# A change to a kernel

A Trainium2 kernel in Tile for eight cores. Each change is traced through the code before it is run; then its result is given, and at the end why.

## The inputs

From the reference program:

~~~python
D_MODEL = 1024
BATCH = 1
SEQ = 256
DEPTH = 1
GRID_W = 64
CTX_LEN = 256
HEAD_DIM = 64
RWKV_WIDTH = D_MODEL
RWKV_HEADS = RWKV_WIDTH // HEAD_DIM
DECAY_LORA = 64
ICLR_LORA = 64
GATE_LORA = 128
GN_EPS = 64e-5
NORM_EPS = 1e-12
CONV_WIDTH = D_MODEL
CONV_GROUPS = CONV_WIDTH // HEAD_DIM
CONV_K = 3
N_EXPERTS = 32
TOP_K = 4
D_FF = D_MODEL
SWIGLU_LIMIT = 7.0
SWIGLU_ALPHA = 1.702
MOE_BLOCK = 256
RMS_EPS = 1e-6
K_OFF = 0
V_OFF = K_OFF + RWKV_WIDTH
DECAY_OFF = V_OFF + RWKV_WIDTH
ICLR_OFF = DECAY_OFF + 2 * DECAY_LORA
STATE_COLS = ICLR_OFF + 2 * ICLR_LORA
R_OFF = STATE_COLS
GLORA_OFF = R_OFF + RWKV_WIDTH
SHIFT_COLS = GLORA_OFF + GATE_LORA
CONV_OFF = SHIFT_COLS
GATE_OFF = CONV_OFF + 3 * CONV_WIDTH
N_IN = GATE_OFF + 2 * D_MODEL
kernel_name = 'hybrid_rwkv7_shortconv_moe_diffusion_block'
~~~

The reference program's inputs, by name, type and shape, before any split over the cores:

~~~text
x: bfloat16 [1, 256, 1024]
c: bfloat16 [1, 1024]
ctx: bfloat16 [1, 256, 1024]
c_ctx: bfloat16 [1024]
w_ada: bfloat16 [1, 1024, 6144]
b_ada: bfloat16 [1, 6144]
norm_pre_mix: bfloat16 [1, 1024]
norm_post_mix: bfloat16 [1, 1024]
norm_pre_ffn: bfloat16 [1, 1024]
norm_post_ffn: bfloat16 [1, 1024]
w_in: bfloat16 [1, 1024, 8576]
mu_shift: bfloat16 [1, 3456]
w0: bfloat16 [1, 2, 1024]
w_decay_up: bfloat16 [1, 2, 64, 1024]
a0: bfloat16 [1, 2, 1024]
w_iclr_up: bfloat16 [1, 2, 64, 1024]
k_k: bfloat16 [1, 1024]
k_a: bfloat16 [1, 1024]
r_k: bfloat16 [1, 16, 64]
w_gate_up: bfloat16 [1, 128, 1024]
ln_x_w: bfloat16 [1, 1024]
ln_x_b: bfloat16 [1, 1024]
conv_w: bfloat16 [1, 3, 1024]
w_out: bfloat16 [1, 1024, 1024]
w_router: bfloat16 [1, 1024, 32]
b_router: bfloat16 [1, 32]
w_exp_in: bfloat16 [1, 32, 1024, 2048]
b_exp_in: bfloat16 [1, 32, 2048]
w_exp_out: bfloat16 [1, 32, 1024, 1024]
b_exp_out: bfloat16 [1, 32, 1024]
~~~

## The kernel

This version passes the check below. Parts that the changes do not touch are left out, as marked.

~~~python
import contextlib
import math
import numpy as np
import concourse.bass as bass
import concourse.tile as tile
from concourse import mybir
BF = mybir.dt.bfloat16
F16 = mybir.dt.float16
F32 = mybir.dt.float32
OP = mybir.AluOpType
AF = mybir.ActivationFunctionType
GROUPS = [list(range(8))]
CEXP = 0.5 * math.exp(-0.5)
LN16 = math.log(16.0)
LN32 = math.log(32.0)
NSLOT = 128
NPRE = 10
NPRE2 = 8
def input_shard_spec():
    a = ("core_a", "core_b", "hbm")
    return {
        "w_ada": (None, None, a), "b_ada": (None, a),
        "w_decay_up": (None, None, None, a), "w_iclr_up": (None, None, None, a),
        "w0": (None, None, a), "a0": (None, None, a),
        "k_k": (None, a), "k_a": (None, a), "r_k": (None, a, None),
        "w_gate_up": (None, None, a), "ln_x_w": (None, a), "ln_x_b": (None, a),
        "conv_w": (None, None, a), "w_out": (None, a, None),
        "w_exp_in": (None, a, None, None), "b_exp_in": (None, a, None),
        "w_exp_out": (None, a, None, None), "b_exp_out": (None, a, None),
    }
def _const_table():
    p = np.arange(128)[:, None]
    f = np.arange(128)[None, :]
    same = (p // 32) == (f // 32)
    st16 = np.zeros((128, 128))
# ... lines 36 to 47 left out
def _sel_table():
    t = np.zeros((128, 8), np.float32)
    p = np.arange(128)
    for j in range(4):
        t[:, j] = p % 4 == j
    t[:, 4] = p % 2 == 0
    t[:, 5] = p % 2 == 1
    t[:, 6] = p < 64
    t[:, 7] = p >= 64
    return t
def kernel(tc, ins, outs):
    nc = tc.nc
    V, S, G, T, SY = nc.vector, nc.scalar, nc.gpsimd, nc.tensor, nc.sync
# ... lines 61 to 65 left out
    def cost(eng, o, fast=False):
        if not hasattr(o, "shape"):
            o = o.ap
        n = 1
        for v in o.shape[1:]:
            n *= v
        load[eng] += 0.04 + n * 0.00086 if eng == "S" else 0.06 + n * (0.0006 if fast else 0.00105)
    def tt(eng, o, a, b, op):
        if eng is V:
            cost("V", o, True)
        return eng.tensor_tensor(out=o, in0=a, in1=b, op=op)
    def ts(eng, o, a, s1, op0, s2=None, op1=None):
        if eng is V:
            cost("V", o, True)
        if op1 is None:
            return eng.tensor_scalar(out=o, in0=a, scalar1=s1, scalar2=None, op0=op0)
        return eng.tensor_scalar(out=o, in0=a, scalar1=s1, scalar2=s2, op0=op0, op1=op1)
    def stt(o, a, s, b, op0, op1):
        cost("V", o)
        return V.scalar_tensor_tensor(out=o, in0=a, scalar=s, in1=b, op0=op0, op1=op1)
    def act(o, i, f, **k):
        cost("S", o)
        return S.activation(o, i, f, **k)
    def mm(o, l, r, start=True, stop=True, **k):
        return T.matmul(o, l, r, start=start, stop=stop, **k)
    def evac(o, i, scale=None, eng=None):
        n = 1
        for v in o.shape[1:]:
            n *= v
        if eng == "S" or eng is None and load["S"] + n * 0.00086 <= load["V"] + n * 0.00105:
            cost("S", o)
            return S.activation(o, i, AF.Copy) if scale is None else act(o, i, AF.Copy, scale=scale)
        cost("V", o)
        return V.tensor_copy(o, i) if scale is None else V.tensor_scalar(out=o, in0=i, scalar1=scale, scalar2=None, op0=OP.mult)
    def after(a, b):
        tc.add_manual_dep(a.ins, b.ins.name, mybir.DependencyInfo(mybir.DependencyClass.NoSync, mybir.DependencyReason.DATA), reason="issue order")
    def rebalance():
        load["V"] = load["S"] = 0.0
    w1 = ins["w_exp_in"][0]
    w2 = ins["w_exp_out"][0]
    with tc.tile_pool(name="glob", bufs=1) as gp, tc.tile_pool(name="wexp", bufs=NPRE) as wp, contextlib.ExitStack() as octx:
        cst = gp.tile([128, 20, 128], F16, name="cst")
        ident = cst[:, C_ID, :]
        x2T = gp.tile([128, 8, 32], F32, name="x2T")
        g2n = gp.tile([128, 8], F32, name="g2n")
        h2all = gp.tile([128, 2, 1024], F16, name="h2all")
        gall = gp.tile([128, 2, 4], F32, name="gall")
        wchunks = {}
        def wsrc(e, part):
            if part < 4:
                fo = 1024 * (part % 2) + 512 * (part // 2)
                return w1[e, :, fo:fo + 512] if isinstance(e, int) else w1[e, :, fo:fo + 512].rearrange("o k f -> (o k) f")
            fo = 512 * (part - 4)
            return w2[e, :, fo:fo + 512] if isinstance(e, int) else w2[e, :, fo:fo + 512].rearrange("o k f -> (o k) f")
        def load_chunk(e, part, wp_=None):
            t = (wp_ or wp).tile([128, 8, 512], BF, name="wc", tag="wc")
            SY.dma_start(t[:], wsrc(e, part).rearrange("(k p) f -> p k f", p=128))
            wchunks[e, part] = t
        with contextlib.ExitStack() as mctx:
            mp = mctx.enter_context(tc.tile_pool(name="mix", bufs=1))
            pp = mctx.enter_context(tc.tile_pool(name="psm", bufs=8, space=bass.MemoryType.PSUM))
            mgc = tc.tile_pool(name="mixg", bufs=1, side="right")
            mgp = mgc.__enter__()
            mwc = tc.tile_pool(name="mixw", bufs=1)
            mw_ = mwc.__enter__()
            mac = tc.tile_pool(name="mixa", bufs=1)
            ma = mac.__enter__()
            def bank(dt=F32):
                return pp.tile([128, 512 if dt == F32 else 1024], dt, name="bk", tag="bk")
            prm = mp.tile([128, 128], BF, name="prm")
            rows = {}
            nrow = [0]
            def prow(key, ap, n, eng):
                rows[key] = nrow[0]
                eng.dma_start(prm[nrow[0]:nrow[0] + n, :], ap)
                nrow[0] += n
            r8 = lambda a: a.rearrange("(k p) -> k p", p=128)
            mu = ins["mu_shift"][0]
            blocks = [("k", 0, 1), ("v", 1024, 1), ("lwa", 2048, 0), ("r", 2304, 1),
                      ("lg", 3328, 0), ("gc", 4480, 1), ("xin", 5504, 1), ("ga", 6528, 1), ("gbr", 7552, 1), ("gb", 3456, 1)]
            wada = ma.tile([128, 8, 768], BF, name="wada", tag="big")
            xt = ma.tile([128, 4, 1024], BF, name="xt")
            xo = mp.tile([32, 1024], BF, name="xo")
            sel = mp.tile([128, 8], F32, name="sel")
            def load_ada(q):
                SY.dma_start(wada[:, 4 * q:4 * q + 4, :],
                             ins["w_ada"][0, 512 * q:512 * q + 512, :].rearrange("(k p) f -> p k f", p=128))
# ... lines 153 to 158 left out
            CC = nrow[0]
# ... lines 160 to 173 left out
            CA = nrow[0]
            wz = {}
            wv = ins["w_in"][0].rearrange("(k p) f -> p k f", p=128)
            wdu = ma.tile([128, 128], BF, name="wdu")
            wiu = ma.tile([128, 128], BF, name="wiu")
            wgu = ma.tile([128, 128], BF, name="wgu")
            def load_z(nm):
                _, off, sh = [b for b in blocks if b[0] == nm][0]
                w = 256 if nm == "lwa" else 128
                t = wz[nm] if nm in wz else (mgp if nm in ("gc", "xin", "ga", "gbr", "gb") else ma).tile([128, 8, w], BF, name="wz_" + nm)
                SY.dma_start(t[:], wv[:, :, bass.ds(off + pid * 128, 128)] if sh else wv[:, :, off:off + w])
                wz[nm] = t
            load_z("k")
            idb = mp.tile([128, 128], BF, name="idb")
            V.tensor_copy(idb[:], ident)
            pc = mp.tile([128, 128], F32, name="pc")
            def col(key, k=0, n=1):
                return pc[:, rows[key] + k:rows[key] + k + n]
            def pcols(a, b):
                pt = bank(BF)
                T.transpose(pt[:, :b], prm[:b, :], idb[:b, :b])
                V.tensor_copy(pc[:, a:b], pt[:, a:b])
            pcols(0, CC)
            sil = ma.tile([128, 8, 2], F16, name="sil")
            tnh = ma.tile([128, 16], F32, name="tnh")
            act(tnh[:], pc[:, :16], AF.Tanh, scale=0.5)
            for s_ in range(2):
                stt(sil[:, :, s_], tnh[:, 8 * s_:8 * s_ + 8], 1.0, pc[:, 8 * s_:8 * s_ + 8], OP.add, OP.mult)
            psm = bank()
            for i in range(6):
                for k in range(8):
                    mm(psm[:, 2 * i:2 * i + 2], wada[:, k, 128 * i:128 * i + 128], sil[:, k, :], k == 0, k == 7)
            modm = ma.tile([128, 6, 2], F32, name="modm")
            ts(V, modm[:], psm[:, :12].rearrange("p (i s) -> p i s", s=2), 0.5, OP.mult)
            tt(V, modm[:], modm[:], col("bada", 0, 6).unsqueeze(2).to_broadcast([128, 6, 2]), OP.add)
            moda = gp.tile([128, 8, 12], F32, name="moda")
# ... lines 210 to 213 left out
            gate_t = ma.tile([128, 8, 256], BF, name="wz_lwa")
# ... lines 215 to 221 left out
            SY.dma_start(cst[:, 1:, :], ctab[:, 1:, :])
            for nm in ("lg", "gc", "xin", "ga", "gbr", "gb"):
                load_z(nm)
            prow("r_k", ins["r_k"][0].flatten().unsqueeze(0), 1, G)
# ... lines 226 to 232 left out
            NR = nrow[0]
            for c in range(2):
                SY.dma_start(xo[16 * c:16 * c + 16, :], ins["x"][0, bass.ds(pid * 16 + 128 * c, 16), :])
            wo = mp.tile([128, 1024], BF, name="wo")
            SY.dma_start(wo[:], ins["w_out"][0])
            wr = mp.tile([128, 8, 32], BF, name="wr")
            G.dma_start(wr[:], ins["w_router"][0].rearrange("(k p) e -> p k e", p=128))
            br = mp.tile([1, 32], BF, name="br")
# ... lines 241 to 244 left out
            gs = mp.tile([128, 8, 2], F32, name="gs")
            for s_ in range(2):
                gs_inst = stt(gs[:, :, s_], mall[:, 8:16, s_], 1.0, col("npm", 0, 8), OP.add, OP.mult)
            nhalf = mp.tile([128, 8], F32, name="nhalf")
            V.memset(nhalf[:], -0.5)
            ss = mp.tile([128, 4], F32, name="ss")
            junk = ma.tile([128, 1024], F16, name="junk")
            rst = mp.tile([128, 4], F32, name="rst")
            dg = ma.tile([128, 4, 128], F16, name="dg")
            bx = ma.tile([128, 2, 6], F32, name="bx")
            ba = ma.tile([128, 2], F32, name="ba")
# ... lines 256 to 270 left out
            hTx = mgp.tile([128, 8, 256], F16, name="hTx")
            hTc = ma.tile([128, 8, 256], F16, name="hTc")
# ... lines 273 to 278 left out
            def zblock(nm, n, w0=0):
                ps = bank()
                sk = dict(skip_group_check=True)
                for k in range(8):
                    if n == 512:
                        mm(ps[:, :256], wz[nm][:, k, w0:w0 + 128], hTc[:, k, :], k == 0, False, **sk)
                    mm(ps[:, n - 256:n], wz[nm][:, k, w0:w0 + 128], hTx[:, k, :], k == 0 and n == 256, k == 7, **sk)
                return ps
            Dm = {}
            def shift_mats(nm, eng):
                n = 256 if nm in ("r", "lg") else 512
                D = ma.tile([128, 7, 128], F16, name="D_" + nm)
                msc = ma.tile([128, 7], F32, name="msc_" + nm)
                m_ = ts(eng, msc[:, 0:6], sel[:, 0:6], col("mu_" + nm), OP.mult)
                after(m_, gs_inst if eng is V else last_pow)
                if eng is V:
                    after(m_, last_dg)
# ... lines 296 to 303 left out
            def zraw(nm, n, w0=0, key=None):
                ps = zblock(nm, n, w0)
                z16 = ma.tile([128, 512], F16, name="z16", tag="z16", bufs=3)
                evac(z16[:, :n], ps[:, :n])
                return z16, n, key or nm
            def shift(zz):
                z16, n, nm = zz
                D = Dm[nm]
# ... lines 312 to 325 left out
            hw0 = mp.tile([128, 4], F32, name="hw0")
            ts(V, hw0[:, 0:2], col("w0", 0, 2), 0.5, OP.mult)
            ts(V, hw0[:, 2:4], col("a0", 0, 2), 0.5, OP.mult)
            cka = mp.tile([128, 1], F32, name="cka")
            ts(V, cka[:], col("k_a"), -1.0, OP.mult, 2.0, OP.add)
            bls = mp.tile([128, 2], F32, name="bls")
            V.memset(bls[:, 0:1], -LN16)
            V.memset(bls[:, 1:2], -LN32)
            b16 = mp.tile([128, 1], F32, name="b16")
            V.memset(b16[:], LN16)
            smask = ma.tile([128, 512], F32, name="smask")
# ... lines 337 to 339 left out
            for d in range(2):
                dl = ma.tile([128, 16], F32, name=f"dl{d}")
# ... lines 342 to 344 left out
            k16 = mw_.tile([128, 512], F16, name="k16")
            v16 = mw_.tile([128, 512], F16, name="v16")
            r16 = mw_.tile([128, 256], F16, name="r16")
            la16 = ma.tile([128, 512], F16, name="la16")
            tl16 = ma.tile([128, 512], F16, name="tl16")
            sg16 = ma.tile([128, 256], F16, name="sg16")
            sel2 = sel[:, 6:8]
            scr = ma.tile([128, 6, 512], F32, name="scr", tag="big")
            ep = mp.tile([128, 2, 16], F32, name="ep")
            At, Bt, Kt, Rt, kd2, ex, tas = [], [], [], [], [], [], []
            dcs = {}
            def decay_a(d):
# ... lines 357 to 361 left out
                C = scr[:, 2 + d, :]
# ... lines 363 to 365 left out
                mc = ma.tile([128, 16], F32, name=f"mc{d}")
                lc = ma.tile([128, 16], F32, name=f"lc{d}")
# ... lines 368 to 374 left out
                if d == 0:
                    tt(G, dl[:, 0:15], mc[:, 1:16], lc[:, 0:15], OP.add)
                else:
                    tt(G, dl[:, 1:8], lc[:, 0:7], mc[:, 1:8], OP.add)
                    tt(G, dl[:, 9:16], lc[:, 8:15], mc[:, 9:16], OP.add)
                    tt(G, dl[:, 0:1], lc[:, 15:16], mc[:, 0:1], OP.add)
                dcs[d] = C, Dx
            def decay_b(d):
                C, Dx = dcs[d]
                eA = ma.tile([128, 512], F16, name=f"eA{d}")
                eB = ma.tile([128, 512], F16, name=f"eB{d}")
                eR = ma.tile([128, 256], F16, name=f"eR{d}")
                if d == 0:
                    act(eB[:], C, AF.Exp, scale=-1.0, bias=bls[:, 1:2])
                    act(eA[:], Dx, AF.Exp)
                    act(eR[:], C[:, 256:], AF.Exp, bias=bls[:, 0:1])
                else:
                    act(eB[:], Dx, AF.Exp, bias=bls[:, 1:2])
                    act(eA[:], C, AF.Exp, scale=-1.0)
# ... lines 394 to 396 left out
            def iclr(d):
                pa = bank()
                mm(pa[:], wiu[64 * d:64 * d + 64, :], la16[64 * d:64 * d + 64, :])
                ta = ma.tile([128, 512], F16, name=f"ta{d}")
                act(ta[:], pa[:], AF.Tanh, scale=0.5, bias=hw0[:, 2 + d:3 + d])
                kd = mw_.tile([128, 512], F16, name=f"kd{d}")
                act(kd[:], ta[:], AF.Identity, scale=col("k_a"), bias=cka[:])
                tt(V, kd[:], kd[:], k16[:], OP.mult)
                tas.append(ta)
                kd2.append(kd)
# ... lines 407 to 414 left out
            ksq = ma.tile([128, 512], F32, name="ksq")
            act(ksq[:], psk[:], AF.Square, scale=col("k_k"))
            evac(k16[:], psk[:], eng="S")
            kq = ma.tile([128, 512], F16, name="kq")
# ... lines 419 to 424 left out
            kn = mw_.tile([128, 8], F32, name="kn")
# ... lines 426 to 435 left out
            kne = ma.tile([128, 8, 64], F16, name="kne")
# ... lines 437 to 440 left out
            kk16 = mw_.tile([128, 512], F16, name="kk16")
# ... lines 442 to 444 left out
            for d in range(2):
                eA, eB, eR = ex[d]
                at = mw_.tile([128, 512], F16, name=f"at{d}")
                bt = mw_.tile([128, 512], F16, name=f"bt{d}")
                kt = mw_.tile([128, 512], F16, name=f"kt{d}")
                rt = mw_.tile([128, 256], F16, name=f"rt{d}")
# ... lines 451 to 461 left out
            g1n = mp.tile([128, 8], F32, name="g1n")
            tt(V, g1n[:], mall[:, 16:24, 0], col("npo", 0, 8), OP.mult)
            gs2 = mp.tile([128, 8], F32, name="gs2")
            stt(gs2[:], mall[:, 32:40, 0], 1.0, col("npf", 0, 8), OP.add, OP.mult)
            tt(V, g2n[:], mall[:, 40:48, 0], col("nqf", 0, 8), OP.mult)
            sh2 = mall[:, 24:32, 0]
            raw = {}
            psg = bank()
            mm(psg[:, :256], wgu[:], sg16[:])
            gg = mw_.tile([128, 256], F16, name="gg")
            evac(gg[:], psg[:, :256], eng="S")
            for nm in ("gc", "xin", "gb", "ga", "gbr"):
                raw[nm] = mw_.tile([128, 256], F16, name="raw_" + nm)
            def gate_block(nm):
                psl = zblock(nm, 256)
                if nm in ("ga", "gbr"):
                    act(raw[nm][:], psl[:, :256], AF.Tanh, scale=0.5)
                else:
                    evac(raw[nm][:], psl[:, :256], eng="S")
            epsc = gp.tile([128, 2], F32, name="epsc")
            G.memset(epsc[:, 0:1], 1e-6)
            G.memset(epsc[:, 1:2], 64e-5 / 256)
            dum = gp.tile([128, 2], F32, name="dum")
# ... lines 485 to 492 left out
            cv = mw_.tile([128, 256], F16, name="cv")
            bvl = raw["ga"]
            rb = raw["xin"]
            rkc = mp.tile([128, 1], F32, name="rkc")
            def branch_a():
                u16 = raw["gc"]
                tt(V, u16[:], u16[:], raw["xin"][:], OP.mult)
                ts(V, cv[:], u16[:], col("conv", 1), OP.mult)
                stt(cv[:, 1:], u16[:, :255], col("conv", 0), cv[:, 1:], OP.mult, OP.add)
            def branch_b():
                u16 = raw["gc"]
                stt(cv[:, :255], u16[:, 1:], col("conv", 2), cv[:, :255], OP.mult, OP.add)
                tt(V, cv[:], raw["gb"][:], cv[:], OP.mult)
                stt(cv[:], raw["gbr"][:], 1.0, cv[:], OP.add, OP.mult)
            def branch_c():
                stt(gg[:], raw["ga"][:], 1.0, gg[:], OP.add, OP.mult)
                ts(V, rkc[:], col("r_k"), 0.25, OP.mult)
                tt(V, rb[:], kd2[0][:, 256:], kd2[1][:, 256:], OP.add)
                stt(rb[:], rb[:], rkc[:], r16[:], OP.mult, OP.mult)
            def branch_d():
                psb = bank()
                mm(psb[:, :256], cst[:, C_BLK, :], rb[:])
                tt(V, bvl[:], psb[:, :256], v16[:, 256:], OP.mult)
                stt(bvl[:], bvl[:], col("ln_x_b"), gg[:], OP.add, OP.mult)
                tt(V, cv[:], cv[:], bvl[:], OP.add)
                ts(V, gg[:], gg[:], col("ln_x_w"), OP.mult)
            mac.__exit__(None, None, None)
            mkc = tc.tile_pool(name="mixk", bufs=1, reuse_waits="tile")
            mk_ = mkc.__enter__()
            mbc = tc.tile_pool(name="mixb", bufs=1, reuse_waits="tile")
            mb_ = mbc.__enter__()
            RHS = mk_.tile([128, 2, 2, 4, 128], F16, name="RHS")
            Btok = mk_.tile([128, 2, 4, 128], F16, name="Btok")
            Ktok = mk_.tile([128, 2, 4, 128], F16, name="Ktok")
            Vtok = mk_.tile([128, 4, 128], F16, name="Vtok")
            def tok_v():
                pv = bank(F16)
                for i in range(4):
                    T.transpose(pv[:, 128 * i:128 * i + 128], v16[:, 128 * i:128 * i + 128], ident)
                evac(Vtok[:].rearrange("p i c -> p (i c)"), pv[:, :512], eng="S")
            def tok(d, which):
                src = (At, Bt, Kt)[which][d]
                pv = bank(F16)
                for i in range(4):
                    T.transpose(pv[:, 128 * i:128 * i + 128], src[:, 128 * i:128 * i + 128], ident)
                if which == 0:
                    evac(RHS[:, :, d, :, 0:64], pv[:, :512].rearrange("p (i h c) -> p h i c", i=4, h=2), eng="S")
                else:
                    evac((None, Btok, Ktok)[which][:, d, :, :].rearrange("p i c -> p (i c)"), pv[:, :512], eng="S")
            rebalance()
            nWZ = mk_.tile([128, 2, 2, 4, 128], F16, name="nWZ")
            PT = mk_.tile([128, 2, 2, 2, 128], F16, name="PT")
            QT = mk_.tile([128, 2, 2, 2, 128], F16, name="QT")
            GT = mk_.tile([128, 2, 2, 128], F16, name="GT")
            M16 = mk_.tile([128, 2, 16, 64], F16, name="M16")
            N16 = mk_.tile([128, 2, 16, 64], F16, name="N16")
            S0 = mk_.tile([128, 2, 16, 64], F16, name="S0")
            I4 = ident.unsqueeze(1).to_broadcast([128, 4, 128])
            sk = dict(skip_group_check=True)
            def cm(c0, flip=False):
                m_ = cst[:, c0 + 1:c0 - 1:-1, :] if flip else cst[:, c0:c0 + 2, :]
                return m_.unsqueeze(2).to_broadcast([128, 2, 2, 128])
            def masked(o, ps, c0, flip=False, eng=V):
                return tt(eng, o, ps, cm(c0, flip), OP.mult)
            def v4(ps):
                return ps[:].rearrange("p (d i c) -> p d i c", d=2, i=2)
            def qn(ap4):
                return ap4.rearrange("p d i c -> p (d i c)")
            def q4(t, q):
                return t[:, q // 2, q % 2, :]
            units = {}
            def tl4(nm, ph, h, bufs=1):
                return mb_.tile([128, 2, 2, 128], F16, name=f"{nm}{h}{ph}", tag=f"{nm}{h}{ph}", bufs=bufs)
            def unit_a(ph, h):
                hs = slice(64 * h, 64 * h + 64)
                psA = bank()
                for q in range(4):
                    d, ii = q // 2, q % 2
                    sl = slice(128 * (2 * ph + ii), 128 * (2 * ph + ii) + 128)
                    mm(psA[:, 128 * q:128 * q + 128], At[d][hs, sl], Bt[d][hs, sl])
                Lm = tl4("Lm", ph, h)
                masked(Lm[:], v4(psA), C_STR)
                X1 = tl4("E", ph, h)
                masked(X1[:], Lm[:], C_OFF)
                ofs = []
                for lv in range(4):
                    of = tl4(f"of{lv}", ph, h)
                    if lv == 0:
                        masked(of[:], Lm[:], C_OFF + 2)
                    ofs.append(of)
                X = tl4("X", ph, h, 2)
                tt(G, X[:].rearrange("p d i c -> p (d i) c"), X1[:].rearrange("p d i c -> p (d i) c"), I4, OP.add)
                units.setdefault(ph, {})[h] = [Lm, X1, X, None, ofs]
            def unit_of(ph, h, lv):
                masked(units[ph][h][4][lv][:], units[ph][h][0][:], C_OFF + 2 + 2 * lv, eng=G)
            def unit_t(ph, h):
                u = units[ph][h]
                psT = bank(F16)
                for q in range(4):
                    T.transpose(psT[:, 128 * q:128 * q + 128], q4(u[1], q), ident)
                Y = tl4("Y", ph, h, 2)
                tt(V, Y[:].rearrange("p d i c -> p (d i) c"), psT[:, :512].rearrange("p (q c) -> p q c", q=4), I4, OP.add)
                u[3] = Y
            def unit_b(ph, h):
                hs = slice(64 * h, 64 * h + 64)
                psB = bank()
                for q in range(4):
                    d, ii = q // 2, q % 2
                    sl = slice(128 * (2 * ph + ii), 128 * (2 * ph + ii) + 128)
                    mm(psB[:, 128 * q:128 * q + 128], Kt[d][hs, sl], At[d][hs, sl])
                Bm = tl4("Bm", ph, h)
                masked(Bm[:], v4(psB), C_STR, flip=True)
                return Bm
            def unit_v(ph, h, Bm):
                hs = slice(64 * h, 64 * h + 64)
                psV = bank()
                for q in range(4):
                    mm(psV[:, 64 * q:64 * q + 64], q4(Bm, q), Vtok[:, 2 * ph + q % 2, hs])
                evac(RHS[:, h, :, 2 * ph:2 * ph + 2, 64:128], psV[:, :256].rearrange("p (d i c) -> p d i c", d=2, i=2))
            def level_e(ph, lv):
                for h in range(2):
                    u = units[ph][h]
                    psE = bank()
                    for q in range(4):
                        mm(psE[:, 128 * q:128 * q + 128], q4(u[4][lv], q), q4(u[3], q))
                    E = tl4("E", ph, h, 1)
                    tt(V, E[:].rearrange("p d i c -> p (d i) c"), psE[:].rearrange("p (q c) -> p q c", q=4), I4, OP.add)
                    u.append(E)
            def level_xy(ph, lv):
                for h in range(2):
                    u = units[ph][h]
                    E = u.pop()
                    X = u[2]
                    psY = bank()
                    for q in range(4):
                        mm(psY[:, 128 * q:128 * q + 128], q4(X, q), q4(E, q))
                    Yn = tl4("Y", ph, h, 2)
                    evac(qn(Yn[:]), psY[:])
                    if lv < 3:
                        psX = bank()
                        for q in range(4):
                            mm(psX[:, 128 * q:128 * q + 128], q4(E, q), q4(X, q))
                        Xn = tl4("X", ph, h, 2)
                        evac(qn(Xn[:]), psX[:])
                        u[2] = Xn
                    u[3] = Yn
            def apply_t(ph):
                for h in range(2):
                    Y = units[ph][h][3]
                    psW = bank()
                    for q in range(4):
                        mm(psW[:, 128 * q:128 * q + 128], q4(Y, q), RHS[:, h, q // 2, 2 * ph + q % 2, :])
                    evac(nWZ[:, h, :, 2 * ph:2 * ph + 2, :], psW[:].rearrange("p (d i c) -> p d i c", d=2, i=2), -1.0)
            def pq(h):
                hs = slice(64 * h, 64 * h + 64)
                psP, psQ = bank(), bank()
                for q in range(4):
                    d, ii = q // 2, q % 2
                    sl = slice(256 + 128 * ii, 384 + 128 * ii)
                    rs = slice(128 * ii, 128 * ii + 128)
                    mm(psP[:, 128 * q:128 * q + 128], Bt[d][hs, sl], Rt[d][hs, rs])
                    mm(psQ[:, 128 * q:128 * q + 128], Kt[d][hs, sl], Rt[d][hs, rs])
                masked(PT[:, h], v4(psP), C_INC)
                masked(QT[:, h], v4(psQ), C_INC)
            def chunk_mn(ph, j):
                js = slice(32 * j, 32 * j + 32)
                psM, psN = bank(), bank()
                mm(psM[:, :256].rearrange("p (q c) -> p q c", q=4), ident, cst[:, C_ST16, 0:64].unsqueeze(1).to_broadcast([128, 4, 64]), True, False, **sk)
                for h in range(2):
                    hs = slice(64 * h, 64 * h + 64)
                    for q in range(4):
                        d, i = q // 2, 2 * ph + q % 2
                        mm(psM[hs, 64 * q:64 * q + 64], nWZ[js, h, d, i, 0:64], Btok[js, d, i, hs], False, True, tile_position=(32 * j, 64 * h), **sk)
                        mm(psN[hs, 64 * q:64 * q + 64], Ktok[js, d, i, hs], Vtok[js, i, hs], True, False, tile_position=(32 * j, 64 * h))
                        mm(psN[hs, 64 * q:64 * q + 64], Btok[js, d, i, hs], nWZ[js, h, d, i, 64:128], False, True, tile_position=(32 * j, 64 * h))
                for t_, p_ in ((M16, psM), (N16, psN)):
                    tv = t_[:].rearrange("p d (i j) c -> p d i j c", j=4)
                    evac(tv[:, :, 2 * ph:2 * ph + 2, j, :], p_[:, :256].rearrange("p (d i c) -> p d i c", d=2, i=2))
            orders = [list(range(16)), list(range(7, -1, -1)) + list(range(15, 7, -1))]
            def chain(step):
                for d in range(2):
                    c, cn = orders[d][step], orders[d][step + 1]
                    if step == 0:
                        ts(V, S0[:, d, cn, :], N16[:, d, c, :], ep[:, d, c:c + 1], OP.mult)
                        continue
                    pS = bank()
                    mm(pS[:, :64], ident, N16[:, d, c, :], True, False, **sk)
                    for h in range(2):
                        hs = slice(64 * h, 64 * h + 64)
                        mm(pS[hs, :64], M16[hs, d, c, :], S0[hs, d, c, :], False, h == 1, tile_position=(64 * h, 64 * h), **sk)
                    if d == 0:
                        ts(V, S0[:, d, cn, :], pS[:, :64], ep[:, d, c:c + 1], OP.mult)
                    else:
                        act(S0[:, d, cn, :], pS[:, :64], AF.Copy, scale=ep[:, d, c:c + 1])
            def gt():
                psG = bank()
                for d in range(2):
                    mm(psG[:, 256 * d:256 * d + 256], ident, Rt[d][:], d == 0, False, **sk)
                for h in range(2):
                    hs = slice(64 * h, 64 * h + 64)
                    for q in range(4):
                        d, ii = q // 2, q % 2
                        mm(psG[hs, 128 * q:128 * q + 128], nWZ[:, h, d, 2 + ii, 0:64], PT[:, h, d, ii, :], False, True, **sk)
                evac(GT[:].rearrange("p d i c -> p (d i c)"), psG[:])
            for ph in range(2):
                for h in range(2):
                    unit_a(ph, h)
            for lv in range(1, 4):
                for ph in range(2):
                    for h in range(2):
                        unit_of(ph, h, lv)
            for ph in range(2):
                for h in range(2):
                    unit_t(ph, h)
            tok_v()
            level_e(0, 0)
            tok(0, 0)
            tok(1, 0)
            level_xy(0, 0)
            level_e(1, 0)
            gate_block("gc")
            level_e(0, 1)
            level_xy(1, 0)
            b0 = [unit_b(0, h) for h in range(2)]
            level_xy(0, 1)
            level_e(1, 1)
            for h in range(2):
                unit_v(0, h, b0[h])
            gate_block("xin")
            level_e(0, 2)
            level_xy(1, 1)
            tok(0, 1)
            tok(0, 2)
            level_xy(0, 2)
            level_e(1, 2)
            b1 = [unit_b(1, h) for h in range(2)]
            level_e(0, 3)
            level_xy(1, 2)
            tok(1, 1)
            tok(1, 2)
            for h in range(2):
                unit_v(1, h, b1[h])
            level_xy(0, 3)
            level_e(1, 3)
            gate_block("gb")
            apply_t(0)
            level_xy(1, 3)
            gate_block("ga")
            chunk_mn(0, 0)
            chunk_mn(0, 3)
            chain(0)
            apply_t(1)
            mbc.__exit__(None, None, None)
            gate_block("gbr")
            mgc.__exit__(None, None, None)
            act(dum[:, 0:1], raw["gbr"][:, 0:1], AF.Abs_reciprocal_sqrt)
            wp2 = octx.enter_context(tc.tile_pool(name="wexp2", bufs=NPRE2, side="right", reuse_waits="tile"))
            for e, p_ in order[NPRE:NPRE + NPRE2]:
                load_chunk(e, p_, wp2)
            chunk_mn(0, 1)
            chunk_mn(0, 2)
            chain(1)
            fill = [lambda: pq(0), lambda: chunk_mn(1, 0), lambda: chunk_mn(1, 3), lambda: pq(1), lambda: chunk_mn(1, 1), lambda: chunk_mn(1, 2)]
            for step in range(2, 8):
                chain(step)
                fill.pop(0)()
            py = [bank(), bank()]
            pyv = [p_[:, :128].rearrange("p (i c) -> p i c", i=2) for p_ in py]
            def y_intra(h, ii):
                hs = slice(64 * h, 64 * h + 64)
                for d in range(2):
                    mm(pyv[h][:, ii, :], QT[:, h, d, ii, :], Vtok[:, 2 + ii, hs], d == 0 and ii == 0, False, **sk)
                    mm(pyv[h][:, ii, :], PT[:, h, d, ii, :], nWZ[:, h, d, 2 + ii, 64:128], False, False, **sk)
            def y_state(step):
                for d in range(2):
                    c = orders[d][step] - 8
                    ii, j = c // 4, c % 4
                    for h in range(2):
                        hs = slice(64 * h, 64 * h + 64)
                        mm(pyv[h][32 * j:32 * j + 32, ii, :], GT[hs, d, ii, 32 * j:32 * j + 32], S0[hs, d, 8 + c, :],
                           False, step == 15 and d == 1, tile_position=(64 * h, 32 * j), **sk)
            fill = [gt, lambda: (y_intra(0, 0), y_intra(0, 1), branch_a()), lambda: (y_intra(1, 0), y_intra(1, 1), branch_b()), branch_c, branch_d]
            for step in range(8, 15):
                chain(step)
                if fill:
                    fill.pop(0)()
                else:
                    for s_ in ([8, 9, 10, 11, 12] if step == 13 else [step - 1]):
                        y_state(s_)
            y_state(14)
            y_state(15)
            bst = mk_.tile([128, 2, 2, 6], F32, name="bst")
            bag = mk_.tile([128, 2, 2, 2], F32, name="bag")
            rsd = mk_.tile([128, 2, 2], F32, name="rsd")
            yn = mk_.tile([128, 2, 128], F16, name="yn")
            for ii in range(2):
                for h in range(2):
                    V.bn_stats(bst[:, ii, h, :], pyv[h][:, ii, :])
            for ii in range(2):
                for h in range(2):
                    V.bn_aggr(bag[:, ii, h, :], bst[:, ii, h, :])
            act(rsd[:], bag[:, :, :, 1], AF.Abs_reciprocal_sqrt, bias=epsc[:, 1:2])
            for ii in range(2):
                for h in range(2):
                    ts(V, yn[:, ii, 64 * h:64 * h + 64], pyv[h][:, ii, :], bag[:, ii, h, 0:1], OP.subtract, rsd[:, ii, h:h + 1], OP.mult)
            pyt = bank(F16)
            for ii in range(2):
                T.transpose(pyt[:, 128 * ii:128 * ii + 128], yn[:, ii, :], ident)
            mg = mp.tile([128, 256], F16, name="mg")
            tt(V, mg[:], pyt[:, :256], gg[:], OP.mult)
            tt(V, mg[:], mg[:], cv[:], OP.add)
            mkc.__exit__(None, None, None)
            mwc.__exit__(None, None, None)
            md_ = mctx.enter_context(tc.tile_pool(name="mixc", bufs=1, reuse_waits="tile"))
            mo_ = octx.enter_context(tc.tile_pool(name="moei", bufs=1, side="right", reuse_waits="tile"))
            binT = mo_.tile([128, 4, 128], BF, name="binT")
            G.memset(binT[:], 0.0)
            SY.dma_start(binT[:16], ins["b_exp_in"][0].rearrange("e (r p) -> r e p", p=128))
            boT = mo_.tile([128, 4, 128], BF, name="boT")
            G.memset(boT[:], 0.0)
            SY.dma_start(boT[:8], ins["b_exp_out"][0].rearrange("e (r p) -> r e p", p=128))
            idb16 = mo_.tile([128, 16], BF, name="idb16")
            G.tensor_copy(idb16[:], cst[:, C_ID, :16])
            onb = mo_.tile([128, 1], BF, name="onb")
            G.memset(onb[:], 1.0)
            x2o = mo_.tile([32, 1024], F16, name="x2o")
            gsu = [mo_.tile([128, 3, 512], F16, name=f"gsu{i}") for i in range(2)]
            yTs = mo_.tile([128, 8, NSLOT], F16, name="yTs")
            for t_ in gsu + [yTs]:
                G.memset(t_[:], 0.0)
            mxs = md_.tile([128, 8, 8, 32], F16, name="mxs")
            mxr = md_.tile([128, 8, 256], F16, name="mxr")
            for dp in range(4):
                po = bank()
                for dd in range(2):
                    dt = 2 * dp + dd
                    mm(po[:, 256 * dd:256 * dd + 256], wo[:, 128 * dt:128 * dt + 128], mg[:])
                evac(mxs[:, :, 2 * dp:2 * dp + 2, :].rearrange("p s d (c q) -> p (d c) s q", c=2), po[:].rearrange("p (j s q) -> p j s q", j=4, s=8), 0.5, eng="SV"[dp % 2])
            with tc.collective(replica_groups=GROUPS, shared_outs=[mxr[:]], sems=1, stream="mix") as cc:
                cc.remote_dma_broadcast_einops(mxr[:], mxs[:].rearrange("p s d t -> p s (d t)"), remote_sem=cc.sems[0], rearrange="R p S f -> S p R f")
                cc.wait_inc(cc.sems[0], 16, acquire=[mxr[:]])
            xoT = md_.tile([128, 8, 32], F32, name="xoT")
            px = bank(BF)
            for k in range(8):
                T.transpose(px[:, 32 * k:32 * k + 32], xo[:, 128 * k:128 * k + 128], idb[:32, :32])
            V.tensor_copy(xoT[:].rearrange("p k t -> p (k t)"), px[:, :256])
            def colrms(pool, pbank, src, nm):
                sq = pool.tile([128, 256], BF, name="sq" + nm)
                act(sq[:], src, AF.Square)
                p1 = pbank()
                for k in range(8):
                    mm(p1[:, :32], cst[:, C_ONE, :], sq[:, 32 * k:32 * k + 32], k == 0, k == 7)
                rc = pool.tile([128, 32], F32, name="rc" + nm)
                act(rc[:], p1[:, :32], AF.Abs_reciprocal_sqrt, scale=1.0 / 1024, bias=epsc[:, 0:1])
                return rc, rc[:].unsqueeze(1).to_broadcast([128, 8, 32])
            def kb(ap):
                return ap.unsqueeze(2).to_broadcast([128, 8, 32])
            wide = cst[:, 0:4, :].rearrange("p a b -> p (a b)")
            wr32 = md_.tile([128, 8, 32], F32, name="wr32")
            V.tensor_copy(wr32[:], wr[:])
            def warm(n, t_=None):
                t_ = [bank(), bank()]
                for i in range(n):
                    mm(t_[i % 2][:], ident, wide)
            warm(7)
            pmx = bank()
            for r in range(8):
                mm(pmx[:, :256], ident, mxr[:, r, :], r == 0, r == 7)
            pmv = pmx[:, :256].rearrange("p (k t) -> p k t", k=8)
            _, rb1 = colrms(md_, bank, pmx[:, :256], "a")
            tt(V, x2T[:], pmv, kb(g1n[:]), OP.mult)
# ... lines 864 to 866 left out
            x2h = md_.tile([128, 8, 32], F16, name="x2h")
            G.tensor_copy(x2h[:], x2T[:])
            h2T = md_.tile([128, 8, 32], F32, name="h2T")
# ... lines 870 to 872 left out
            h2h = md_.tile([128, 8, 32], F16, name="h2h")
            V.tensor_copy(h2h[:], h2T[:])
            act(dum[0:32, 1:2], rc2[0:32, 0:1], AF.Exp, scale=0.0)
            pl = bank()
            mm(pl[:32, :32], cst[0:1, C_ONE, :32], br[:], True, False)
# ... lines 878 to 890 left out
            mx8 = md_.tile([32, 8], F32, name="mx8")
            gte = md_.tile([32, 32], F32, name="gte")
            gsm = md_.tile([32, 1], F32, name="gsm")
            h2o = md_.tile([32, 1024], F16, name="h2o")
# ... lines 895 to 898 left out
            after(h_, e_)
            after(act(dum[0:32, 0:1], mx8[:, 0:1], AF.Sigmoid, scale=0.0), h_)
            V.tensor_copy(h2o[:, 512:], ptk[1][:32, 0:512])
            stt(gte[:], pl[:32, :32], mx8[:, 3:4], gte[:], OP.is_ge, OP.mult)
# ... lines 903 to 914 left out
        with tc.tile_pool(name="moe", bufs=1, reuse_waits="tile") as ep_, tc.tile_pool(name="pse", bufs=1, space=bass.MemoryType.PSUM) as pq:
            rebalance()
            def bank2(dt=F32):
                return pq.tile([128, 512 if dt == F32 else 1024], dt, name="bq", tag="bq", bufs=2)
            pxt = [pq.tile([128, 512], F32, name=f"pxt{i}") for i in range(2)]
            pgt = [pq.tile([128, 512], F32, name=f"pgt{i}") for i in range(4)]
            for e, p_ in order[NPRE + NPRE2:]:
                load_chunk(e, p_)
            msk4 = ep_.tile([128, 2, 4], F16, name="msk4")
# ... lines 924 to 930 left out
            cnt = ep_.tile([1, 5], mybir.dt.int32, name="cnt")
            ts(V, cnt[:, 0:4], pp_[0:1, 8:12], float(NSLOT), OP.min, 1.0, OP.max)
            V.tensor_reduce(cnt[:, 4:5], pp_[0:1, 8:12], axis=mybir.AxisListType.X, op=OP.max)
            ET = mybir.EngineType
# ... lines 935 to 937 left out
            def shapes(e):
                one, slots, four = cregs[T]
                return T.move_shape([T.shape_register(3 * e + i) for i in range(3)],
                                    [[(one, nreg[e]), (one, one), (one, one), (one, one)],
                                     [(one, nreg[e]), (slots, four), (one, one), (one, one)],
                                     [(0, nreg[e]), (one, four), (one, one), (one, one)]])
            def shapes2(e):
                for q_ in (V, S):
                    one, slots, four = cregs[q_]
                    q_.move_shape([q_.shape_register(e)], [[(one, nreg[e]), (slots, four), (one, one), (one, one)]])
            shapes(0)
            def dv(q_, e, ap):
                return ap.rearrange("p (f s) -> p f s", f=4).shape_from_register(q_.shape_register(e))
            pos = ep_.tile([128, 2, 4], F32, name="pos")
            stt(pos[:].rearrange("p c e -> p (c e)"), pp_[:, :8], 1.0, msk4[:].rearrange("p c e -> p (c e)"), OP.add, OP.mult)
            ts(V, pos[:], pos[:], -1.0, OP.add)
            Sel = ep_.tile([128, 2, 4, NSLOT], BF, name="Sel")
            SelT = ep_.tile([128, 4, 256], F16, name="SelT")
            iota = cst[:, C_IOTA, :]
            def select(e, p_):
                for c in range(2):
                    i_ = ts(V, Sel[:, c, e, :], iota, p_(c), OP.is_equal)
                return i_
            def select_t(e):
                sg = ep_.tile([128, 2, NSLOT], F16, name="SelG", tag="SelG", bufs=2)
                pt_ = bank2(F16)
                for c in range(2):
                    ts(V, sg[:, c, :], iota, pos[:, c, e:e + 1], OP.is_equal, gall[:, c, e:e + 1], OP.mult)
                    T.transpose(pt_[:, 128 * c:128 * c + 128], sg[:, c, :], ident)
                evac(SelT[:, e, :], pt_[:, :256], eng="S")
            ye = ep_.tile([128, 4, 1024], F16, name="ye")
            xes = {}
            def gather(e):
                xe = ep_.tile([128, 8, NSLOT], BF, name="xe", tag="xe", bufs=2)
                sr = T.shape_register(3 * e)
                for hf in range(2):
# ... lines 974 to 978 left out
                    if hf == 0:
                        V.tensor_copy(dv(V, e, ov), dv(V, e, pxt[hf][:]))
                    else:
                        S.activation(dv(S, e, ov), dv(S, e, pxt[hf][:]), AF.Copy)
                xes[e] = xe
            acs = {}
            sigs = []
            def gate_up(e, hf):
                xe = xes[e]
                if hf == 0:
                    acs[e] = ep_.tile([128, 8, NSLOT], BF, name="ac", tag="ac", bufs=2)
                s1, s2, s3 = (T.shape_register(3 * e + i) for i in range(3))
                g_, s_, u_ = (gsu[hf][:, i, :] for i in range(3))
                for w in range(2):
                    pg = pgt[2 * hf + w]
# ... lines 994 to 998 left out
                    if w == 0:
                        ts(V, dv(V, e, g_), dv(V, e, pg[:]), 7.0, OP.min)
                        sigs.append(S.activation(dv(S, e, s_), dv(S, e, g_), AF.Sigmoid, scale=1.702))
                    else:
                        ts(V, dv(V, e, u_), dv(V, e, pg[:]), 7.0, OP.min, -7.0, OP.max)
                        ts(V, dv(V, e, u_), dv(V, e, u_), 1.0, OP.add)
                tt(V, u_, u_, g_, OP.mult)
                tt(V, acs[e][:, 4 * hf:4 * hf + 4, :].rearrange("p k s -> p (k s)"), u_, s_, OP.mult)
            def down(e):
                sr = T.shape_register(3 * e)
                for n in range(2):
# ... lines 1010 to 1017 left out
                    if n == 0:
                        V.tensor_copy(dv(V, e, ov), dv(V, e, py[:]))
                    else:
                        S.activation(dv(S, e, ov), dv(S, e, py[:]), AF.Copy)
            def down_t(e):
                for n in range(2):
                    pt_ = bank2(F16)
                    for dd in range(4):
                        T.transpose(pt_[:, 128 * dd:128 * dd + 128], yTs[:, 4 * n + dd, :], ident)
                    evac(ye[:, e, 512 * n:512 * n + 512], pt_[:, :512], eng="VS"[n])
            wp2_row = ep_.tile([1, 2048], BF, name="brow", tag="y4")
            borow = ep_.tile([1, 1024], BF, name="borow", tag="z2")
            s0_ = select(0, lambda c: pos[:, c, 0:1])
            for l_ in loads:
                if l_.ins.engine == ET.DVE:
# ... lines 1033 to 1038 left out
            for e in range(1, 4):
                select(e, lambda c: pos[:, c, e:e + 1])
            def rest():
                wb = [p_.tile([128, 8, 512], BF, name="wc", tag="wc") for p_ in (wp, wp, wp, wp, wp2, wp2)]
                sc, sd = (wp2.tile([128, 4096], F16, name="wc", tag="wc") for _ in range(2))
                brow = wp2_row[:]
                with tc.For_i(0, 4, 1) as ei:
# ... lines 1046 to 1050 left out
                    pg2 = ep_.tile([128, 2, 2], F32, name="pg2")
# ... lines 1052 to 1112 left out
            fxs = ep_.tile([128, 8, 8, 32], F16, name="fxs", tag="x4")
            fxr = ep_.tile([128, 8, 256], F16, name="fxr")
# ... lines 1115 to 1128 left out
            with tc.If(cmax > NSLOT, preferred_fallthrough_block=False):
                rest()
            act(dum[0:32, 0:1], fxs[0:32, 0, 0, 0:1], AF.Abs_reciprocal_sqrt, scale=0.0, bias=epsc[0:32, 0:1])
            with tc.collective(replica_groups=GROUPS, shared_outs=[fxr[:]], sems=1, stream="ffn") as cc:
                cc.remote_dma_broadcast_einops(fxr[:], fxs[:].rearrange("p s d t -> p s (d t)"), remote_sem=cc.sems[0], rearrange="R p S f -> S p R f")
# ... lines 1134 to 1139 left out
            sqc = ep_.tile([128, 256], BF, name="sqc")
            act(sqc[:], pmx[:, :256], AF.Square)
            fo16 = ep_.tile([128, 8, 32], F16, name="fo16")
# ... lines 1143 to 1146 left out
            rcc = ep_.tile([32, 1], F32, name="rcc")
            act(rcc[:], prs[:32, 0:1], AF.Abs_reciprocal_sqrt, scale=1.0 / 1024, bias=epsc[:32, 0:1])
            oo = ep_.tile([32, 1024], BF, name="oo", tag="z2")
            for hf in range(2):
# ... lines 1151 to 1155 left out
            oall = ep_.tile([128, 2, 1024], BF, name="oall", tag="x4")
# ... lines 1157 to 1164 left out
~~~

## The check

Each version is built for the chip and then run in the instruction-level simulator with its race detector on. The run must end, and the outputs must be finite and agree with the reference within bounds. A version can fail by a data race, a semaphore race, a deadlock, NaN or inf, wrong values, a read of memory that it has not written, or a refusal by the build. The simulator fills memory that was never written with NaN and refuses most reads of bytes that still belong to an earlier tile. Tile gives a tile its slot at its first write; tiles of one tag take their slots in the order in which the code first writes them, while other ready work may be reordered; a deadlock over slots is found when the kernel is built.

## Change 1, to the kernel above

~~~diff
--- before.py
+++ after.py
@@ -694,14 +694,17 @@
                         d, ii = q // 2, q % 2
                         mm(psG[hs, 128 * q:128 * q + 128], nWZ[:, h, d, 2 + ii, 0:64], PT[:, h, d, ii, :], False, True, **sk)
                 evac(GT[:].rearrange("p d i c -> p (d i c)"), psG[:])
+            def release_gates():
+                mbc.__exit__(None, None, None)
+                gate_block("gbr")
+                mgc.__exit__(None, None, None)
+                act(dum[:, 0:1], raw["gbr"][:, 0:1], AF.Abs_reciprocal_sqrt)
             for ph in range(2):
                 for h in range(2):
                     unit_a(ph, h)
-            for lv in range(1, 4):
-                for ph in range(2):
+                for lv in range(1, 4):
                     for h in range(2):
                         unit_of(ph, h, lv)
-            for ph in range(2):
                 for h in range(2):
                     unit_t(ph, h)
             tok_v()
@@ -709,53 +712,54 @@
             tok(0, 0)
             tok(1, 0)
             level_xy(0, 0)
-            level_e(1, 0)
+            b0 = [unit_b(0, h) for h in range(2)]
+            level_e(0, 1)
             gate_block("gc")
-            level_e(0, 1)
-            level_xy(1, 0)
-            b0 = [unit_b(0, h) for h in range(2)]
             level_xy(0, 1)
-            level_e(1, 1)
             for h in range(2):
                 unit_v(0, h, b0[h])
-            gate_block("xin")
+            level_e(1, 0)
             level_e(0, 2)
-            level_xy(1, 1)
+            level_xy(1, 0)
+            level_xy(0, 2)
             tok(0, 1)
             tok(0, 2)
-            level_xy(0, 2)
-            level_e(1, 2)
-            b1 = [unit_b(1, h) for h in range(2)]
             level_e(0, 3)
-            level_xy(1, 2)
+            level_e(1, 1)
+            level_xy(0, 3)
             tok(1, 1)
             tok(1, 2)
-            for h in range(2):
-                unit_v(1, h, b1[h])
-            level_xy(0, 3)
-            level_e(1, 3)
-            gate_block("gb")
+            level_xy(1, 1)
             apply_t(0)
-            level_xy(1, 3)
-            gate_block("ga")
+            level_e(1, 2)
             chunk_mn(0, 0)
             chunk_mn(0, 3)
             chain(0)
+            b1 = [unit_b(1, h) for h in range(2)]
+            level_xy(1, 2)
+            chunk_mn(0, 1)
+            chunk_mn(0, 2)
+            chain(1)
+            chain(2)
+            for h in range(2):
+                unit_v(1, h, b1[h])
+            chain(3)
+            gate_block("xin")
+            level_e(1, 3)
+            chain(4)
+            gate_block("gb")
+            chain(5)
+            level_xy(1, 3)
+            chain(6)
+            gate_block("ga")
+            chain(7)
             apply_t(1)
-            mbc.__exit__(None, None, None)
-            gate_block("gbr")
-            mgc.__exit__(None, None, None)
-            act(dum[:, 0:1], raw["gbr"][:, 0:1], AF.Abs_reciprocal_sqrt)
+            release_gates()
             wp2 = octx.enter_context(tc.tile_pool(name="wexp2", bufs=NPRE2, side="right", reuse_waits="tile"))
             for e, p_ in order[NPRE:NPRE + NPRE2]:
                 load_chunk(e, p_, wp2)
-            chunk_mn(0, 1)
-            chunk_mn(0, 2)
-            chain(1)
-            fill = [lambda: pq(0), lambda: chunk_mn(1, 0), lambda: chunk_mn(1, 3), lambda: pq(1), lambda: chunk_mn(1, 1), lambda: chunk_mn(1, 2)]
-            for step in range(2, 8):
-                chain(step)
-                fill.pop(0)()
+            chunk_mn(1, 0)
+            chunk_mn(1, 3)
             py = [bank(), bank()]
             pyv = [p_[:, :128].rearrange("p (i c) -> p i c", i=2) for p_ in py]
             def y_intra(h, ii):
@@ -771,13 +775,13 @@
                         hs = slice(64 * h, 64 * h + 64)
                         mm(pyv[h][32 * j:32 * j + 32, ii, :], GT[hs, d, ii, 32 * j:32 * j + 32], S0[hs, d, 8 + c, :],
                            False, step == 15 and d == 1, tile_position=(64 * h, 32 * j), **sk)
-            fill = [gt, lambda: (y_intra(0, 0), y_intra(0, 1), branch_a()), lambda: (y_intra(1, 0), y_intra(1, 1), branch_b()), branch_c, branch_d]
+            fill = [lambda: (chunk_mn(1, 1), chunk_mn(1, 2)), lambda: pq(0), lambda: pq(1), gt, lambda: (y_intra(0, 0), y_intra(0, 1), branch_a(), branch_b()), lambda: (y_intra(1, 0), y_intra(1, 1), branch_c(), branch_d())]
             for step in range(8, 15):
                 chain(step)
                 if fill:
                     fill.pop(0)()
                 else:
-                    for s_ in ([8, 9, 10, 11, 12] if step == 13 else [step - 1]):
+                    for s_ in range(8, 14):
                         y_state(s_)
             y_state(14)
             y_state(15)
~~~

### Trace

1. Hunks in order.
   - `release_gates()` is a new closure. It holds `mbc.__exit__`, `gate_block("gbr")`, `mgc.__exit__` and the `dum` activation.
   - The setup loop now runs `unit_a`, `unit_of` and `unit_t` per `ph`. Tags: Lm, E, of0..of3, X, Y, plus banks `bk`.
   - The middle schedule is reordered: levels, `unit_b`/`unit_v`, `tok`, `gate_block`, `apply_t(0)`, `chunk_mn(0,*)`, then `chain(0)` to `chain(7)`, all ahead of `apply_t(1)`. Buffers: RHS, nWZ, Btok, Ktok, M16, N16, S0, raw.
   - The old `fill` for steps 2..7 is gone; `chunk_mn(1,0)` and `chunk_mn(1,3)` stand before `py`.
   - The second `fill` has six entries, and `y_state` for 8..13 runs in one trip. Buffers: PT, QT, GT, `py`.

2. Setup loop. With the new indentation, the `lv` and `h` loops lie inside `for ph`. The calls are `unit_a(0,0)`, `unit_a(0,1)`, `unit_of(0,h,1..3)`, `unit_t(0,h)`, then the same for ph 1. `unit_of` reads `units[ph][h][0]` and `[4][lv]`, both set by `unit_a` of the same ph. `unit_t` reads `u[1]`, also set there. Could the queues block each other? GpSimd does the X adds and the `unit_of` masks from `Lm`, which is in SBUF; they wait on vector writes. Vector's Y add for ph 0 waits on PE transposes of X1, which wait on vector work already issued. No edge points forward, and GpSimd touches no PSUM.

3. Level order. For ph 0: e0, xy0, e1, xy1, e2, xy2, e3, xy3. For ph 1 the order is the same: e0 follows `unit_v(0)`, xy0 follows `level_e(0,2)`, e1 follows `level_e(0,3)`, xy1 follows the `tok(1,*)` calls, e2 follows `apply_t(0)`, xy2 follows `b1`, e3 follows `gate_block("xin")`, xy3 follows `chain(5)`. `u.append(E)` is always matched by `u.pop()` before the next append of that unit.

4. Slots. E has bufs=1 under tag `E{h}{ph}`. X1 occupies it first; its readers are the X add and `unit_t`, both before `level_e(ph,0)` writes. Each later E is read by its own `level_xy` before the next `level_e` of that ph. Y has two slots: Yn at level lv is written while the old Y's last reader, `level_e(ph,lv)`, is already issued. X has two likewise. The tag carries both h and ph, so mixing the phases cannot make them compete. Can a first write wait on something later? Every reader of the earlier tile stands before the new writer, so no cycle.

5. RHS and nWZ. `tok_v` writes Vtok; `tok(0,0)` and `tok(1,0)` write columns 0:64 for all four i. `unit_v(0,h)` writes columns 64:128 for i 0,1 before `apply_t(0)`. `unit_v(1,h,b1[h])` writes i 2,3 after `chain(2)`, ahead of `apply_t(1)`. `b1` is made before it. `apply_t(0)` comes after `level_xy(0,3)`, `apply_t(1)` after `level_xy(1,3)`, so each uses the final Y. Fully written in both cases.

6. Chunks in phase 0. `chunk_mn(0,0)` reads Btok and Ktok for both d: the four calls `tok(0,1)`, `tok(0,2)`, `tok(1,1)`, `tok(1,2)` all precede `apply_t(0)`. It gives c = 4i+j = 0,4; `chunk_mn(0,3)` gives 3,7. `chain(0)` reads N16 at c=0 (d 0) and c=7 (d 1): present. `chunk_mn(0,1)` and `(0,2)` then give 1,5 and 2,6 before `chain(1)`, which needs 1 and 6. Chains 2..7 need 2..7 and 5..0: all present.

7. Does running chains 2..7 ahead of `apply_t(1)` read anything of ph 1? `chain(7)` reads c=7 for d 0 and c=0 for d 1, and writes S0 at 8 and 15. It only scales by `ep`. S0 at c is written by the chain one step earlier in each direction. No ph 1 data enters.

8. Phase 1 chunks. After `apply_t(1)`, `chunk_mn(1,0)` gives 8,12 and `(1,3)` gives 11,15. `chain(8)` needs 8 and 15: present. The first fill entry runs after `chain(8)` and gives 9,13 and 10,14. `chain(9)` needs 9 and 14, `chain(10)` 10 and 13, `chain(11)` 11 and 12, `chain(14)` 14 and 9. All written.

9. Fill and outputs. Entries pop at steps 8 to 13: chunks, `pq(0)`, `pq(1)`, `gt`, intra for h 0, intra for h 1. `gt` at step 11 reads PT of both h, written at 9 and 10. `y_intra` at 12 and 13 reads QT, PT and nWZ at 2+ii. Is the list empty exactly once? Steps 8..14 make seven trips, six pops, so step 14 alone takes the else and runs `y_state` for 8..13. Then 14 and 15 follow. Each step is added once; S0 at 15 and 8 come from `chain(14)`.

10. PSUM. `py` takes its two slots at first write, now steps 12 and 13; the rest of the eight banks serve `pS` and the branch matmul. Other banks are evacuated within their own calls, so none waits on `py`. In `y_intra` only `d == 0 and ii == 0` starts: it clears the bank's bits for all quadrants. The ii=1 columns are then overwritten first and added after, as the Trainium skill's page on PSUM states for a matmul without `first_mm`. `y_state` never precedes it. Would its two row tiles share a bank? `pyv[h]` gives row tile 64h its own bank. In `chain`, the two row tiles write disjoint partition halves of `pS`, and that code is unaltered.

11. Gates. All five `gate_block` calls remain: gc, xin, gb, ga, then gbr inside `release_gates()`. All run before `mgc.__exit__`, so `wz` and `hTx` are live. The mb pool closes after `apply_t(1)`, its last reader. The call reaches `wp2` creation after the right-side pool closed, so the chunk loads that land on its bytes wait for gate readers already issued.

12. Branches. `branch_a` reads raw xin before `branch_c` overwrites it as `rb`; `branch_c` reads raw ga before `branch_d` overwrites it as `bvl`. The tuple order a, b then c, d keeps this. `kd2`, `r16` and `v16` live in `mw_`, closed later.

13. Engine choice. `evac` may choose differently because `load` grows in another order; both arms are legal for PSUM input and F16 SBUF output. Could `pq` be the later pool? That `as pq` binding runs after every fill lambda has been called.

14. Weighing: no missing producer, double use or cycle appears. The riskiest new access is `chain(8)` reading c=8 and 15 so soon after `apply_t(1)`; it is closed by `chunk_mn(1, 0)` and `chunk_mn(1, 3)` before the loop. The forecast is a pass.

Verdict before the run: it passes the check (chance of passing: 90 in 100).

### Result

The version passed the check.

## Why change 1 passed

A near version read memory that it had not written, or went out of bounds:

~~~text
concourse.bass_interp.WorkerFailure: Worker process crashed during simulation: 1 (exit code 1), 2 (exit code 1), 3 (exit code 1), 4 (exit code 1), 5 (exit code 1), 6 (exit code 1), 7 (exit code 1), 8 (exit code 1)
Worker 1 raised RuntimeError: Attempt to read data for sbuf tensor Btok_736 (id: 131) accessed memory that's potentially conflicting with
- scr_450 (line 352, id: 83)
(The other workers' errors are in this exception's `raised`, and on stderr.)
~~~

From that version to this one:

~~~diff
--- before.py
+++ after.py
@@ -728,4 +728,6 @@
             level_e(1, 1)
             level_xy(0, 3)
+            tok(1, 1)
+            tok(1, 2)
             level_xy(1, 1)
             apply_t(0)
@@ -739,6 +741,4 @@
             chunk_mn(0, 2)
             chain(1)
-            tok(1, 1)
-            tok(1, 2)
             chain(2)
             for h in range(2):
~~~

The reorder could most easily have broken in the first `chunk_mn(0, 0)`. Its loop covers q = 0..3 with `d, i = q // 2, 2 * ph + q % 2`, so q = 2 and 3 read `Btok[js, d, i, hs]` and `Ktok[js, d, i, hs]` with d = 1. Only `tok(1, 1)` and `tok(1, 2)` write those halves. In this version both calls stand before `level_xy(1, 1)`, `apply_t(0)` and `chunk_mn(0, 0)`.

The near version had them after `chain(1)`, so all four phase-0 `chunk_mn` calls preceded them in the code. Tile takes dependencies in code order and cannot make a read wait for a write that comes later. The d = 1 half of Btok, 1024 of its 2048 bytes per partition, then still held older bytes. The message names them: `scr_450`, the tile `scr` of the closed pool `mixa`, under the new `Btok`.

The message gives no instruction. The likely first reader is the q = 2 matmul into `psM`, which takes `Btok` before `Ktok` is reached. The refusal of a read of an earlier tile's bytes is the check's rule; the missing producer follows from the code. The passing kernel before the change also had both `tok(1, ...)` calls ahead of `chunk_mn(0, 0)`.

On a chip. No chip run of this version is shown, and a pass in the simulator leaves that open.

The trace in hindsight. The forecast was right. Step 6 decided it: it listed the four `tok` calls before `apply_t(0)` and noted that `chunk_mn(0,0)` reads both d. The near run confirms that this order is needed.

Step 7 is false in "It only scales by `ep`": for steps above 0, `chain` also adds `N16` and `M16` times `S0` in `pS` before scaling. Its conclusion stands, since `chain(7)` uses c = 7 and c = 0, both phase 0.

Step 14 ranked `chain(8)` as riskiest, whereas the near version broke at the d = 1 half of Btok, already closed in step 6. The pass settles the slot question of step 4, since a deadlock over slots is found when the kernel is built; it settles the bank question of step 10 for the simulator only. No step rested on left-out lines.

To carry over. When calls are moved so that a consumer runs earlier, expand every index the consumer loops over, here both d in `chunk_mn`, and check that each slice has its producing call ahead of it in the code.
